# A change to a kernel

A Trainium2 kernel in Tile. Each change is traced through the code before it is run; then its result is given, and at the end why.

## The inputs

From the reference program:

~~~python
D_MODEL = 1024
BATCH = 1
SEQ = 1024
DEPTH = 1
D_MIX = D_MODEL
D_SGU = D_MIX // 2
SGU_GROUPS = 4
SGU_GROUP_DIM = D_SGU // SGU_GROUPS
CHUNK = 128
N_HEADS = 8
HEAD_DIM = (D_MIX - D_SGU) // N_HEADS
N_KV_HEADS = 2
GQA_GROUP = N_HEADS // N_KV_HEADS
ROT_DIM = HEAD_DIM // 4
ROPE_THETA = 500000.0
IDX_HEADS = 8
IDX_DIM = 64
TOPK_MAX = 256
Q_BLOCK = 128
D_FF = 4 * D_MODEL
EPS = 1e-6
COL_SIZES = (D_SGU, D_SGU,
             N_HEADS * HEAD_DIM,
             N_KV_HEADS * HEAD_DIM,
             N_KV_HEADS * HEAD_DIM,
             IDX_HEADS * IDX_DIM,
             IDX_DIM,
             IDX_HEADS)
D_IN = sum(COL_SIZES)
kernel_name = "hybrid_sgu_dsa_block"
_first_inputs = setup_inputs
_narrow_inputs = setup_inputs
~~~

The reference program's inputs, by name, type and shape:

~~~text
x: float32 [1, 1024, 1024]
c: float32 [1, 1024]
positions: int32 [1, 1024]
w_ada: float32 [1, 1024, 6144]
b_ada: float32 [1, 6144]
g_pre_mix: float32 [1, 1024]
w_in: float32 [1, 1024, 2376]
g_sgu_v: float32 [1, 512]
w_spatial: float32 [1, 4, 128, 128]
b_spatial: float32 [1, 4, 128]
g_out_sgu: float32 [1, 512]
g_out_attn: float32 [1, 512]
w_out: float32 [1, 1024, 1024]
g_post_mix: float32 [1, 1024]
g_pre_ffn: float32 [1, 1024]
w_ff1: float32 [1, 1024, 4096]
w_ff2: float32 [1, 4096, 1024]
g_post_ffn: float32 [1, 1024]
~~~

## The kernel

This version passes the check below.

~~~python
import math
from contextlib import ExitStack
import concourse.bass as bass
import concourse.tile as tile
from concourse import mybir
from concourse._compat import with_exitstack
from concourse.masks import make_identity
F32 = mybir.dt.float32
F32R = mybir.dt.float32r
BF = mybir.dt.bfloat16
I32 = mybir.dt.int32
AF = mybir.ActivationFunctionType
OP = mybir.AluOpType
PSUM = bass.MemoryType.PSUM
P = 128
S = 1024
D = 1024
NB = 8
KD = 8
DFF = 4096
EPS = 1e-6
TOPK = 256
NEG = -3.0e38
BIG = float(2.0 ** 100)
SGN = -2147483648
INV_FREQ = [float.fromhex(h) for h in (
    "0x1.0000000000000p+0", "0x1.8d275e0000000p-3", "0x1.3411900000000p-5", "0x1.ddee9c0000000p-8",
    "0x1.72ba440000000p-10", "0x1.1f91f00000000p-12", "0x1.be21880000000p-15", "0x1.5a0f4e0000000p-17")]
C_U, C_V, C_Q, C_K, C_VAL, C_QI, C_KI = 0, 512, 1024, 1536, 1664, 1792, 2304
@with_exitstack
def trunk(ctx, tc, x, c, positions, w_ada, b_ada, g_pre_mix, w_in, g_sgu_v, w_spatial, b_spatial,
          g_out_sgu, g_out_attn, w_out, g_post_mix, g_pre_ffn, w_ff1, w_ff2, g_post_ffn, out, dbg=None):
    nc = tc.nc
    V, A, G, T = nc.vector, nc.scalar, nc.gpsimd, nc.tensor
    x2d = x[0]
    out2d = out[0]
    w_ada, w_in, w_out, w1, w2, w_sp = w_ada[0], w_in[0], w_out[0], w_ff1[0], w_ff2[0], w_spatial[0]
    uid = [0]
    def nm(s):
        uid[0] += 1
        return f"{s}_{uid[0]}"
    def bcast_rows(src, n, parts=P):
        return bass.AP(tensor=src.tensor, offset=src.offset, ap=[[0, parts], [1, n]])
    def rows(src, r0, n):
        return bass.AP(tensor=src.tensor, offset=src.offset + r0 * P, ap=[[P, n], [1, P]])
    cst = ctx.enter_context(tc.tile_pool(name="cst", bufs=1))
    hm = ctx.enter_context(tc.tile_pool(name="hm", bufs=2))
    wp = ctx.enter_context(tc.tile_pool(name="wp", bufs=12))
    rp = ctx.enter_context(tc.tile_pool(name="rp", bufs=2))
    ps = ctx.enter_context(tc.tile_pool(name="ps", bufs=2, space=PSUM))
    def p_mm():
        return ps.tile([P, 512], F32, tag="mm", name=nm("mm"))
    def p_tr():
        return ps.tile([P, 512], F32, tag="tr", name=nm("tr"), bufs=3)
    def p_lg():
        return ps.tile([P, 512], F32, tag="lg", name=nm("lg"), bufs=3)
    def ct(shape, dt, name):
        return cst.tile(shape, dt, tag=name, name=name)
    def push(name, side="left"):
        st = ExitStack()
        return st, st.enter_context(tc.tile_pool(name=name, bufs=1, side=side, reuse_waits="tile"))
    def stage(n):
        tc.cur_priority = n * 100000
    def after(ins, prev):
        if prev is not None:
            tc.add_manual_dep(ins.ins, prev.ins.name,
                              mybir.DependencyInfo(mybir.DependencyClass.NoSync, mybir.DependencyReason.DATA),
                              reason="one activation table at a time")
    stage(1)
    ident = ct([P, P], F32, "ident")
    make_identity(nc, ident)
    ones = ct([P, 1], F32, "ones")
    V.memset(ones, 1.0)
    mhalf = ct([P, 8], F32, "mhalf")
    V.memset(mhalf, -0.5)
    def rstd_of(dst, ss, n):
        w = ss.shape[-1]
        V.tensor_scalar(dst, ss, 1.0 / n, EPS, op0=OP.mult, op1=OP.add)
        G.tensor_tensor(dst, dst, mhalf[:, :w], op=OP.pow)
    mid_stack, mid = push("mid")
    KS = mid.tile([P, 2, S], F32R, name="KS")
    VV = mid.tile([P, NB, 2, 64], F32, name="VV")
    boff = [P * (b * (b + 1) // 2) for b in range(NB)]
    soff = {b: boff[b] - boff[2] for b in range(2, NB)}
    o0_dram = nc.dram_tensor("o0_scratch", [S, 512], F32, kind="Internal").ap()
    ya_dram = nc.dram_tensor("ya_scratch", [S, 512], F32, kind="Internal").ap()
    b_stack, bp = push("bp", "right")
    BI = bp.tile([P, P * 36], BF, name="BI")
    k_stack, kp = push("kp", "right")
    KI = kp.tile([P, S], F32R, name="KI")
    t0_stack, t0 = push("t0")
    crow = t0.tile([8, P], F32, name="crow")
    nc.scalar.dma_start(crow, rows(c, 0, 8))
    NR = 92
    rtile = t0.tile([NR, P], F32, name="rtile")
    posr = t0.tile([8, P], I32, name="posr")
    XT = {}
    def load_x(j):
        XT[j] = wp.tile([P, D], F32, tag="w", name=nm("x"))
        nc.sync.dma_start(XT[j], x2d[j * P:(j + 1) * P, :])
    ADB = [hm.tile([P, KD, 1024], F32, tag="hm", name=nm("ada")) for _ in range(2)]
    def load_ada(g, ks):
        for k in ks:
            nc.sync.dma_start(ADB[k // 4][:, 2 * (k % 4) + g], w_ada[k * P:(k + 1) * P, g * 1024:(g + 1) * 1024])
    load_ada(0, range(3))
    nc.scalar.dma_start(posr, rows(positions, 0, 8))
    for r0, src, off, n in ((0, g_pre_mix, 0, 8), (8, b_ada, 0, 48), (56, g_pre_ffn, 0, 8), (64, g_out_sgu, 0, 4),
                            (68, g_out_attn, 0, 4), (72, b_spatial, 0, 4), (76, g_post_mix, 0, 8),
                            (84, g_post_ffn, 0, 8)):
        nc.scalar.dma_start(rtile[r0:r0 + n], rows(src, off, n))
    load_ada(0, range(3, KD))
    for i in range(4):
        load_x(i)
        load_ada(1, range(2 * i, 2 * i + 2))
    pc = p_tr()
    T.transpose(pc[:, :8], crow, ident[:8, :8])
    sig = ct([P, 8], F32, "sig")
    A.activation(sig, pc[:, :8], AF.Sigmoid)
    cact = ct([P, 8], F32, "cact")
    V.tensor_tensor(cact, pc[:, :8], sig, op=OP.mult)
    cols = ct([P, NR], F32, "cols")
    pcol = p_tr()
    T.transpose(pcol[:, :NR], rtile, ident[:NR, :NR])
    V.tensor_copy(cols, pcol[:, :NR])
    posf = t0.tile([8, P], F32, name="posf")
    V.tensor_copy(posf, posr)
    pp = p_tr()
    T.transpose(pp[:, :8], posf, ident[:8, :8])
    ang = t0.tile([P, 8, 8], F32, name="ang")
    for f in range(8):
        V.tensor_scalar(ang[:, :, f], pp[:, :8], INV_FREQ[f], None, op0=OP.mult)
    CS = ct([P, 2, 8, 16], F32, "CS")
    MAGIC = 1.5 * 2.0 ** 23
    c1, c2 = 6.28125, 2029.0 / 2.0 ** 20
    c3 = 2 * math.pi - c1 - c2
    for i, (turn, add) in enumerate(((0.25, math.pi / 2), (0.0, 0.0))):
        n_ = t0.tile([P, 64], F32, name=nm("n"))
        a_ = ang.rearrange("p a b -> p (a b)")
        V.tensor_scalar(n_, a_, 1.0 / (2 * math.pi), turn, op0=OP.mult, op1=OP.add)
        V.tensor_scalar(n_, n_, MAGIC, None, op0=OP.add)
        V.tensor_scalar(n_, n_, MAGIC, None, op0=OP.subtract)
        r_ = t0.tile([P, 64], F32, name=nm("r"))
        V.scalar_tensor_tensor(r_, n_, -c1, a_, op0=OP.mult, op1=OP.add)
        V.scalar_tensor_tensor(r_, n_, -c2, r_, op0=OP.mult, op1=OP.add)
        V.scalar_tensor_tensor(r_, n_, -c3, r_, op0=OP.mult, op1=OP.add)
        if add:
            V.tensor_scalar(r_, r_, add, None, op0=OP.add)
        V.tensor_scalar(r_, r_, 3.1415925, -3.1415925, op0=OP.min, op1=OP.max)
        r3 = r_.rearrange("p (a b) -> p a b", a=8)
        for w in range(2):
            A.activation(CS[:, i, :, w * 8:w * 8 + 8], r3, AF.Sin)
    accs = [t0.tile([P, 1024], F32, tag="adacc", name=nm("adacc"), bufs=2) for _ in range(2)]
    for g, acc in enumerate(accs):
        for k in range(KD):
            t = ADB[k // 4][:, 2 * (k % 4) + g]
            if k == 0:
                V.tensor_scalar(acc, t, cact[:, 0:1], None, op0=OP.mult)
            else:
                V.scalar_tensor_tensor(acc, t, cact[:, k:k + 1], acc, op0=OP.mult, op1=OP.add)
    def ada_cols(dst, accs):
        p = p_mm()
        n = 0
        for acc in accs:
            for e in range(acc.shape[-1] // P):
                T.matmul(p[:, n:n + 1], acc[:, e * P:(e + 1) * P], ones, start=True, stop=True)
                n += 1
        V.tensor_copy(dst, p[:, :n])
    mod1 = ct([P, 16], F32, "mod1")
    for g in range(2):
        ada_cols(mod1[:, g * 8:g * 8 + 8], (accs[g],))
    G1 = ct([P, 8], F32, "G1")
    SH1 = ct([P, 8], F32, "SH1")
    V.tensor_tensor(SH1, mod1[:, 0:8], cols[:, 8:16], op=OP.add)
    V.scalar_tensor_tensor(G1, mod1[:, 8:16], 1.0, cols[:, 16:24], op0=OP.add, op1=OP.add)
    V.tensor_tensor(G1, G1, cols[:, 0:8], op=OP.mult)
    def load_w(src, k0, parts, scale=None, nk=2, vec=False, tile_of=None):
        n = sum(q[2] for q in parts)
        r = rp.tile([P, nk, 512], F32, tag="raw", name=nm("raw"))
        for at, col, w in parts:
            nc.sync.dma_start(r[:, :, at:at + w],
                              src[k0 * P:(k0 + nk) * P, col:col + w].rearrange("(k p) n -> p k n", p=P))
        res = []
        for i in range(nk):
            t = tile_of(k0 + i) if tile_of else wp.tile([P, 2, 512], F32R, tag="w", name=nm("w"))
            split_w(t[:, 0, :n], t[:, 1, :n], r[:, i, :n], None if scale is None else scale[:, k0 + i:k0 + i + 1], vec)
            res.append(t)
        return res
    def split_w(hi, lo, r, scale, vec=False):
        if scale is None:
            if vec:
                V.tensor_copy(hi, r)
            else:
                A.activation(hi, r, AF.Copy)
            G.tensor_tensor(lo, r, hi.bitcast(F32), op=OP.subtract)
        else:
            A.activation(hi, r, AF.Copy, scale=scale)
            V.scalar_tensor_tensor(lo, r, scale, hi.bitcast(F32), op0=OP.mult, op1=OP.subtract)
    def w_chunk(src, parts, scale=None, vec=False, tile_of=None):
        res = []
        for k0 in range(0, KD, 2):
            res += load_w(src, k0, parts, scale, vec=vec, tile_of=tile_of)
        return res
    xT = [t0.tile([P, KD, 512], F32, tag="xT", name=nm("xT"), bufs=2) for _ in range(2)]
    hT = [hm.tile([P, 2, KD, 512], F32R, tag="hm", name=nm("hT")) for _ in range(2)]
    ssx = ct([P, 8], F32, "ssx")
    rsx = ct([P, 8], F32, "rsx")
    def pre_norm(j):
        if j not in XT:
            load_x(j)
        xt = XT[j]
        jk = t0.tile([P, 1024], BF, tag="jk", name=nm("jk"), bufs=1)
        A.activation(jk, xt, AF.Square, accum_out=ssx[:, j:j + 1])
        rstd_of(rsx[:, j:j + 1], ssx[:, j:j + 1], D)
        if j < 4:
            A.activation(xt, xt, AF.Copy, scale=rsx[:, j:j + 1])
        else:
            V.tensor_scalar(xt, xt, rsx[:, j:j + 1], None, op0=OP.mult)
        for half in range(2):
            p = p_tr()
            for i in range(4):
                k = half * 4 + i
                T.transpose(p[:, i * P:(i + 1) * P], xt[:, k * P:(k + 1) * P], ident)
            dst = xT[j // 4][:, half * 4:half * 4 + 4, (j % 4) * P:(j % 4 + 1) * P]
            if j < 4 or half == 0:
                A.activation(dst, p.rearrange("p (k t) -> p k t", k=4), AF.Copy)
            else:
                V.tensor_copy(dst, p.rearrange("p (k t) -> p k t", k=4))
    def modulate(hh):
        for k in range(KD):
            g, sh = G1[:, k:k + 1], SH1[:, k:k + 1]
            f = t0.tile([P, 512], F32, tag="hf", name=nm("hf"), bufs=2)
            V.tensor_scalar(f, xT[hh][:, k], g, sh, op0=OP.mult, op1=OP.add)
            hi = hT[hh][:, 0, k]
            A.activation(hi, xT[hh][:, k], AF.Identity, scale=g, bias=sh)
            (G if k % 4 == 3 else V).tensor_tensor(hT[hh][:, 1, k], f, hi.bitcast(F32), op=OP.subtract)
    def proj(p, j, wt, n):
        h, t = hT[j // 4], (j % 4) * P
        for k in range(KD):
            lh, ll = h[:, 0, k, t:t + P], h[:, 1, k, t:t + P]
            T.matmul(p[:, :n], lh, wt[k][:, 0, :n], start=k == 0, stop=False)
            T.matmul(p[:, :n], lh, wt[k][:, 1, :n], start=False, stop=False)
            T.matmul(p[:, :n], ll, wt[k][:, 0, :n], start=False, stop=k == KD - 1)
    def rope(t, j, nh, pool):
        q = t.rearrange("p (h e) -> p h e", h=nh)[:, :, 0:16]
        a = pool.tile([P, 8, 16], F32, tag="ropea", name=nm("ra"), bufs=1)[:, :nh]
        b = pool.tile([P, 8, 16], F32, tag="ropeb", name=nm("rb"), bufs=1)[:, :nh]
        cb = CS[:, 0, j, None, :].to_broadcast([P, nh, 16])
        sb = CS[:, 1, j, None, :].to_broadcast([P, nh, 16])
        G.tensor_tensor(a, q, cb, op=OP.mult)
        G.tensor_tensor(b, q, sb, op=OP.mult)
        G.tensor_tensor(q[:, :, 0:8], a[:, :, 0:8], b[:, :, 8:16], op=OP.subtract)
        G.tensor_tensor(q[:, :, 8:16], a[:, :, 8:16], b[:, :, 0:8], op=OP.add)
    def dup_T(p, t, heads):
        for i, h in enumerate(heads):
            T.transpose(p[:, i * P:(i + 1) * P], t[:, h].rearrange("p w e -> p (w e)"), ident)
    WI = ct([P, NB, 8], F32, "WI")
    wC1 = w_chunk(w_in, [(0, C_K, 128), (128, C_KI, 72), (200, C_VAL, 128)], vec=True)
    for j in range(NB):
        pre_norm(j)
    stage(2)
    modulate(0)
    for j in range(NB):
        if j == 2:
            modulate(1)
        p = p_mm()
        proj(p, j, wC1, 328)
        kv = t0.tile([P, 3, 2, 64], F32, tag="kv", name=nm("kv"), bufs=2)
        A.activation(kv, p[:, :192].rearrange("p (h e) -> p h e", h=3)[:, :, None, :].to_broadcast([P, 3, 2, 64]), AF.Copy)
        A.activation(WI[:, j], p[:, 192:200], AF.Copy, scale=float(8.0 ** -0.5) * 0.125)
        vv = p[:, 200:328].rearrange("p (h e) -> p h e", h=2)
        A.activation(VV[:, j], vv, AF.Copy)
        rope(kv.rearrange("p h w e -> p (h w e)"), j, 6, kp)
        pt = p_tr()
        dup_T(pt, kv, range(3))
        s = slice(j * P, (j + 1) * P)
        pt3 = pt[:, :384].rearrange("p (h t) -> p h t", h=3)
        A.activation(KS[:, :, s], pt3[:, 0:2], AF.Copy)
        A.activation(KI[:, s], pt3[:, 2], AF.Copy)
        V.tensor_tensor(KS[64:128, :, s], pt3[64:128, 0:2], KS[64:128, :, s].bitcast(F32), op=OP.subtract)
        V.tensor_tensor(KI[64:128, s], pt3[64:128, 2], KI[64:128, s].bitcast(F32), op=OP.subtract)
    def q_stack(pool, q, grp, qs):
        qd = pool.tile([P, 4, 2, 64], F32, tag="qd", name=nm("qd"), bufs=1)
        qv = q[:, grp * 256:grp * 256 + 256].rearrange("p (h e) -> p h e", h=4)
        G.tensor_copy(qd, qv[:, :, None, :].to_broadcast([P, 4, 2, 64]))
        pt = p_tr()
        dup_T(pt, qd, range(4))
        A.activation(qs[:, 0], pt, AF.Copy)
        V.tensor_tensor(qs[:, 1], pt, qs[:, 0].bitcast(F32), op=OP.subtract)
        return qs
    def chunks(n):
        m = -(-n // 512)
        return [(i * (n // m), n // m) for i in range(m)]
    t0_stack.close()
    sc_stack, scp = push("scp")
    SC = scp.tile([P, P * 33], F32, name="SC")
    u_stack, up = push("up")
    gvb = up.tile([P, 512], F32, name="gvb")
    nc.sync.dma_start(gvb, bcast_rows(g_sgu_v, 512))
    wsp = wp.tile([P, 4, P], F32, tag="w", name="wsp")
    nc.sync.dma_start(wsp, w_sp.rearrange("g t s -> t g s"))
    G.affine_select(out=wsp, in_=wsp, compare_op=OP.is_ge, fill=0.0, base=0, pattern=[[0, 4], [-1, P]],
                    channel_multiplier=1)
    WM = up.tile([P, 4, P], F32, name="WM")
    pw = p_tr()
    for g in range(4):
        T.transpose(pw[:, g * P:(g + 1) * P], wsp[:, g, :], ident)
    A.activation(WM.rearrange("p a b -> p (a b)"), pw, AF.Copy)
    G.memset(BI[:, :boff[2]], 0.0)
    for b in range(2):
        e = boff[b + 1]
        G.affine_select(out=BI[:, e - P:e], in_=BI[:, e - P:e], compare_op=OP.is_ge, fill=-BIG, base=0,
                        pattern=[[-1, P]], channel_multiplier=1)
    i_stack, ip = push("ip", "right")
    stage(3)
    wC0 = w_chunk(w_in, [(0, C_QI, 512)])
    QI = {}
    IB = (7, 6, 5, 4, 3, 2)
    def qi_proj(b):
        p = p_mm()
        proj(p, b, wC0, 512)
        QI[b] = ip.tile([P, 512], F32, tag="qi", name=nm("qi"), bufs=3)
        A.activation(QI[b], p, AF.Copy)
        rope(QI[b], b, 8, kp)
    def index(b):
        n = P * (b + 1)
        sc = SC[:, soff[b]:soff[b] + n]
        ch = chunks(n)
        for grp in range(2):
            qs = q_stack(ip, QI[b], grp, ip.tile([P, 2, 512], F32R, tag="qs", name=nm("qs"), bufs=2))
            for h4 in range(4):
                h = grp * 4 + h4
                r = ip.tile([P, 1024], F32, tag="relu", name=nm("relu"), bufs=2)
                for c0, w in ch:
                    pl = p_lg()
                    for q in range(2):
                        T.matmul(pl[:, :w], qs[:, q, h4 * P:(h4 + 1) * P], KI[:, c0:c0 + w], start=q == 0, stop=q == 1)
                    A.activation(r[:, c0:c0 + w], pl[:, :w], AF.Relu)
                if h == 0:
                    V.tensor_scalar(sc, r[:, :n], WI[:, b, h:h + 1], None, op0=OP.mult)
                else:
                    V.scalar_tensor_tensor(sc, r[:, :n], WI[:, b, h:h + 1], sc, op0=OP.mult, op1=OP.add)
        G.affine_select(out=sc[:, n - P:], in_=sc[:, n - P:], compare_op=OP.is_ge, fill=NEG, base=0,
                        pattern=[[-1, P]], channel_multiplier=1)
    for i, b in enumerate(IB):
        if i == 0:
            qi_proj(IB[0])
            qi_proj(IB[1])
            qi_proj(IB[2])
        elif i + 2 < len(IB):
            qi_proj(IB[i + 2])
        index(b)
    i_stack.close()
    k_stack.close()
    q_st, qp = push("qp", "right")
    p2_stack, p2 = push("p2", "right")
    mod2 = ct([P, 32], F32, "mod2")
    def ada_sum(g):
        acc = wp.tile([P, 1024], F32, tag="w", name=nm("adacc"))
        for k in range(KD):
            t = wp.tile([P, 1024], F32, tag="w", name=nm("ada"))
            nc.sync.dma_start(t, w_ada[k * P:(k + 1) * P, g * 1024:g * 1024 + 1024])
            if k == 0:
                V.tensor_scalar(acc, t, cact[:, 0:1], None, op0=OP.mult)
            else:
                V.scalar_tensor_tensor(acc, t, cact[:, k:k + 1], acc, op0=OP.mult, op1=OP.add)
        return acc
    G2 = ct([P, 8], F32, "G2")
    SH2 = ct([P, 8], F32, "SH2")
    gate = ct([P, 2, 8], F32, "gate")
    ADA = {}
    def ada_use(g):
        m = mod2[:, (g - 2) * 8:(g - 2) * 8 + 8]
        ada_cols(m, (ADA[g],))
        if g == 3:
            V.tensor_tensor(SH2, m, cols[:, 32:40], op=OP.add)
        elif g == 4:
            V.scalar_tensor_tensor(G2, m, 1.0, cols[:, 40:48], op0=OP.add, op1=OP.add)
            V.tensor_tensor(G2, G2, cols[:, 56:64], op=OP.mult)
        else:
            i, b0, g0 = (0, 24, 76) if g == 2 else (1, 48, 84)
            V.tensor_tensor(gate[:, i], m, cols[:, b0:b0 + 8], op=OP.add)
            V.tensor_tensor(gate[:, i], gate[:, i], cols[:, g0:g0 + 8], op=OP.mult)
    def gate_rows(dst, i):
        for hh in range(2):
            p = p_tr()
            for k in range(4):
                T.matmul(p[:, k * P:(k + 1) * P], gate[:, i, hh * 4 + k:hh * 4 + k + 1].to_broadcast([P, P]), ident,
                         start=True, stop=True)
            A.activation(dst[:, hh * 512:hh * 512 + 512], p, AF.Copy)
    stage(4)
    ssv = ct([P, NB, 4], F32, "ssv")
    ssa = ct([P, NB, 2], F32, "ssa")
    def gating(cc, j, p):
        uv = up.tile([P, 512], F32, tag="uv", name=nm("uv"), bufs=2)
        ge = A.activation(uv, p, AF.Gelu_apprx_tanh)
        vn = up.tile([P, 2, P], F32, tag="vn", name=nm("vn"), bufs=2)
        ss = ssv[:, j, 2 * cc:2 * cc + 2]
        for i in range(2):
            v = uv[:, 256 + i * P:256 + (i + 1) * P]
            V.tensor_tensor_reduce(vn[:, i], v, v, scale=1.0, scalar=0.0, op0=OP.mult, op1=OP.add,
                                   accum_out=ss[:, i:i + 1])
        rstd_of(ss, ss, P)
        G.tensor_tensor(vn.rearrange("p a b -> p (a b)"), uv[:, 256:], gvb[:, cc * 256:cc * 256 + 256], op=OP.mult)
        pg = p_mm()
        ya = up.tile([P, 2, P], F32, tag="ya", name=nm("ya"), bufs=2)
        for i in range(2):
            g = 2 * cc + i
            v = uv[:, 256 + i * P:256 + (i + 1) * P]
            G.tensor_scalar(vn[:, i], vn[:, i], ss[:, i:i + 1], None, op0=OP.mult)
            T.matmul(pg[:, i * P:(i + 1) * P], WM[:, g], vn[:, i], start=True, stop=True)
            V.scalar_tensor_tensor(ya[:, i], pg[:, i * P:(i + 1) * P], cols[:, 72 + g:73 + g],
                                   uv[:, i * P:(i + 1) * P], op0=OP.add, op1=OP.mult)
        A.activation(vn.rearrange("p a b -> p (a b)"), ya.rearrange("p a b -> p (a b)"), AF.Square,
                     accum_out=ssa[:, j, cc:cc + 1])
        nc.sync.dma_start(ya_dram[j * P:(j + 1) * P, 256 * cc:256 * cc + 256], ya.rearrange("p a b -> p (a b)"))
        return ge
    pend = []
    for cc in range(2):
        wt = w_chunk(w_in, [(0, C_U + 256 * cc, 256), (256, C_V + 256 * cc, 256)])
        for j in range(NB):
            p = p_mm()
            proj(p, j, wt, 512)
            pend.append((cc, j, p))
            if len(pend) > 1:
                gating(*pend.pop(0))
    last_gelu = gating(*pend.pop(0))
    wQ = w_chunk(w_in, [(0, C_Q, 512)])
    QT = {}
    OB = (0, 1, 7, 6, 5, 4, 3, 2)
    def q_proj(b):
        p = p_mm()
        proj(p, b, wQ, 512)
        QT[b] = qp.tile([P, 512], F32, tag="q", name=nm("q"), bufs=8)
        A.activation(QT[b], p, AF.Copy)
        rope(QT[b], b, 8, qp)
    for b in OB:
        q_proj(b)
    stage(5)
    def junk(b):
        return BI[:, boff[b]:boff[b] + P * (b + 1)]
    groups = [([6, 7], {6}), ([4, 5], {5}), ([2, 3], {3})]
    GT = []
    for gi, (bs, on_act) in enumerate(groups):
        n = len(bs)
        cnt = ct([P, n], F32, f"cnt{gi}")
        sg = ct([P, n], F32, f"sg{gi}")
        kk = ct([P, n], F32, f"kk{gi}")
        kd = ct([P, n], F32, f"kd{gi}")
        th = ct([P, n], I32, f"th{gi}")
        dd = ct([P, n], I32, f"dd{gi}")
        GT.append((cnt, sg, kk, kd, th, dd))
    def score(b):
        return SC[:, soff[b]:soff[b] + P * (b + 1)]
    def count_d(b, thr, dst):
        V.tensor_scalar(junk(b), score(b), thr, None, op0=OP.is_ge, op1=OP.add, accum_out=dst)
    def select(gi):
        bs, on_act = groups[gi]
        cnt, sg, kk, kd, th, dd = GT[gi]
        for i, b in enumerate(bs):
            n = P * (b + 1)
            count_d(b, 0.0, cnt[:, i:i + 1])
            V.tensor_scalar(sg[:, i:i + 1], cnt[:, i:i + 1], TOPK - 0.5, 2.0, op0=OP.is_ge, op1=OP.mult)
            V.tensor_scalar(sg[:, i:i + 1], sg[:, i:i + 1], 1.0, None, op0=OP.subtract)
            a = (2 * TOPK - 1 - n) / 2.0
            V.tensor_scalar(kd[:, i:i + 1], sg[:, i:i + 1], a, n - TOPK + 1 + a, op0=OP.mult, op1=OP.add)
            if b in on_act:
                V.tensor_scalar(kk[:, i:i + 1], kd[:, i:i + 1], 2.0, -n - 1.5, op0=OP.mult, op1=OP.add)
            else:
                V.tensor_copy(kk[:, i:i + 1], kd[:, i:i + 1])
            V.memset(th[:, i:i + 1], (1 << 30) | (SGN if b in on_act else 0))
            V.tensor_scalar(score(b), score(b), sg[:, i:i + 1], None, op0=OP.mult)
        for bit in range(30, -1, -1):
            for i, b in enumerate(bs):
                t = th[:, i:i + 1].bitcast(F32)
                if b in on_act:
                    A.activation(junk(b), score(b), AF.Sign, bias=t, scale=1.0, accum_out=cnt[:, i:i + 1])
                else:
                    count_d(b, t, cnt[:, i:i + 1])
            V.tensor_tensor(dd, cnt, kk, op=OP.is_lt)
            V.scalar_tensor_tensor(th, dd, bit, th, op0=OP.logical_shift_left, op1=OP.bitwise_xor)
            if bit:
                V.tensor_scalar(th, th, 1 << (bit - 1), None, op0=OP.bitwise_or)
        n = len(bs)
        lo = ct([P, n], I32, f"lo{gi}")
        hi = ct([P, n], I32, f"hi{gi}")
        cy = ct([P, n], I32, f"cy{gi}")
        V.tensor_scalar(th, th, 0x7FFFFFFF, None, op0=OP.bitwise_and)
        V.tensor_scalar(lo, th, 0xFFF, None, op0=OP.bitwise_and)
        V.tensor_scalar(hi, th, 12, None, op0=OP.logical_shift_right)
        V.tensor_scalar(cy, lo, 4095, None, op0=OP.is_equal)
        V.tensor_tensor(hi, hi, cy, op=OP.add)
        V.tensor_scalar(lo, lo, 1, None, op0=OP.add)
        V.tensor_scalar(lo, lo, 0xFFF, None, op0=OP.bitwise_and)
        V.scalar_tensor_tensor(hi, hi, 12, lo, op0=OP.logical_shift_left, op1=OP.bitwise_or)
        for i, b in enumerate(bs):
            if b not in on_act:
                continue
            s = slice(i, i + 1)
            count_d(b, hi[:, s].bitcast(F32), cnt[:, s])
            V.tensor_tensor(dd[:, s], cnt[:, s], kd[:, s], op=OP.is_ge)
            V.copy_predicated(th[:, s], dd[:, s], hi[:, s])
        tf = ct([P, n], F32, f"tf{gi}")
        V.tensor_tensor(tf, th.bitcast(F32), sg, op=OP.mult)
        for i, b in enumerate(bs):
            w = P * (b + 1)
            s = slice(i, i + 1)
            sc = score(b)
            V.tensor_scalar(sc, sc, sg[:, s], None, op0=OP.mult)
            lt = BI[:, boff[b]:boff[b] + w]
            eq = up.tile([P, 1024], BF, tag="uv", name=nm("eq"), bufs=2)[:, :w]
            V.tensor_scalar(lt, sc, tf[:, s], None, op0=OP.is_lt, op1=OP.add, accum_out=cnt[:, s])
            V.tensor_scalar(eq, sc, tf[:, s], BIG, op0=OP.is_equal, op1=OP.mult)
            V.tensor_tensor_scan(sc, eq, eq, 0.0, op0=OP.add, op1=OP.max)
            V.tensor_scalar(cnt[:, s], cnt[:, s], float(TOPK - w), BIG, op0=OP.add, op1=OP.mult)
            V.tensor_tensor(cnt[:, s], cnt[:, s], sc[:, w - 1:w], op=OP.add)
            V.scalar_tensor_tensor(eq, sc, cnt[:, s], eq, op0=OP.is_gt, op1=OP.mult)
            V.scalar_tensor_tensor(lt, lt, -BIG, eq, op0=OP.mult, op1=OP.subtract)
    tc.cur_priority = 250000
    select(0)
    tc.cur_priority = 350000
    select(1)
    tc.cur_priority = 360000
    select(2)
    u_stack.close()
    sc_stack.close()
    stage(6)
    o_stack, op_ = push("op")
    gout = cols[:, 64:72]
    sso = ct([P, NB, 2], F32, "sso")
    mT = {}
    rsa = ct([P, NB], F32, "rsa")
    ssb = ct([P, NB], F32, "ssb")
    rsb = ct([P, NB], F32, "rsb")
    mxs = ct([P, 2, NB, 8], F32, "mxs")
    sms = ct([P, NB, 8], F32, "sms")
    def merge_T(j, half, src):
        h, t = j // 4, (j % 4) * P
        if h not in mT:
            mT[h] = hm.tile([P, 2, KD, 512], F32R, tag="hm", name=nm("mT"))
        p = p_tr()
        for i in range(4):
            T.transpose(p[:, i * P:(i + 1) * P], src[:, i * P:(i + 1) * P], ident)
        p4 = p.rearrange("p (k t) -> p k t", k=4)
        hi = mT[h][:, 0, half * 4:half * 4 + 4, t:t + P]
        A.activation(hi, p4, AF.Copy)
        V.tensor_tensor(mT[h][:, 1, half * 4:half * 4 + 4, t:t + P], p4, hi.bitcast(F32), op=OP.subtract)
    units = [(b, grp, pair) for b in OB for grp in range(2) for pair in range(2)]
    QS, LT, YB, PO, FM = {}, {}, {}, {}, {}
    def logits(u):
        b, grp, pair = units[u]
        ch = chunks(P * (b + 1))
        bias = BI[:, boff[b]:boff[b] + P * (b + 1)]
        for h2 in range(2):
            h4 = pair * 2 + h2
            h = grp * 4 + h4
            L = wp.tile([P, 1024], F32, tag="w", name=nm("L"))[:, :P * (b + 1)]
            top = 3e38
            for i, (c0, cw) in enumerate(ch):
                pl = p_lg()[:, :cw]
                for q in range(2):
                    T.matmul(pl, QS[b, grp][:, q, h4 * P:(h4 + 1) * P], KS[:, grp, c0:c0 + cw], start=q == 0, stop=q == 1)
                V.tensor_tensor_reduce(L[:, c0:c0 + cw], pl, bias[:, c0:c0 + cw], scale=-0.125, scalar=top,
                                       op0=OP.add, op1=OP.min, accum_out=mxs[:, i, b, h:h + 1])
                top = mxs[:, i, b, h:h + 1]
            ex = A.activation(L, L, AF.Exp, scale=-1.0, bias=top, accum_out=sms[:, b, h:h + 1])
            after(ex, last_gelu)
            LT[u, h2] = L
    def values(u):
        b, grp, pair = units[u]
        ns = b + 1
        if pair == 0:
            PO[b, grp] = p_mm()
        po = PO[b, grp]
        for s0 in range(0, ns, 2):
            cnt_s = min(2, ns - s0)
            pt = probs_T(u, s0, cnt_s)
            e = p2.tile([P, 512], F32, tag="pT", name=nm("pT"), bufs=3)
            wd = cnt_s * 256
            A.activation(e[:, :wd], pt[:, :wd], AF.Copy)
            for si in range(cnt_s):
                for h2 in range(2):
                    o = (pair * 2 + h2) * 64
                    first = pair == 0 and s0 + si + h2 == 0
                    mm = T.matmul(po[:, o:o + 64], e[:, (si * 2 + h2) * P:(si * 2 + h2 + 1) * P], VV[:, s0 + si, grp],
                                  start=first, stop=pair == 1 and s0 + si == ns - 1 and h2 == 1)
                    if first:
                        FM[b, grp] = mm
                    else:
                        after(mm, FM[b, grp])
        if pair == 1:
            normed(yb_of(b)[:, grp * 256:grp * 256 + 256].rearrange("p (h e) -> p h e", h=4),
                   po[:, :256].rearrange("p (h e) -> p h e", h=4), b, grp * 4, 4)
    def probs_T(u, s0, cnt_s):
        pt = p_tr()
        for si in range(cnt_s):
            for h2 in range(2):
                T.transpose(pt[:, (si * 2 + h2) * P:(si * 2 + h2 + 1) * P],
                            LT[u, h2][:, (s0 + si) * P:(s0 + si + 1) * P], ident)
        return pt
    def yb_of(b):
        if b not in YB:
            YB[b] = p2.tile([P, 512], F32, tag="yb", name=nm("yb"), bufs=3)
        return YB[b]
    def normed(dst, src, b, h, n):
        V.reciprocal(sms[:, b, h:h + n], sms[:, b, h:h + n])
        V.tensor_tensor(dst, src, sms[:, b, h:h + n, None].to_broadcast([P, n, 64]), op=OP.mult)
    def finish(b):
        yb = YB[b]
        jb = p2.tile([P, 512], BF, tag="jb", name=nm("jb"), bufs=2)
        A.activation(jb, yb, AF.Square, accum_out=ssb[:, b:b + 1])
        rstd_of(rsb[:, b:b + 1], ssb[:, b:b + 1], 512)
        V.tensor_scalar(yb, yb, rsb[:, b:b + 1], None, op0=OP.mult)
        merge_T(b, 1, yb)
    def finish_a(b):
        ya = p2.tile([P, 512], F32, tag="yb", name=nm("ya"), bufs=3)
        nc.sync.dma_start(ya, ya_dram[b * P:(b + 1) * P, :])
        V.tensor_tensor(rsa[:, b:b + 1], ssa[:, b, 0:1], ssa[:, b, 1:2], op=OP.add)
        rstd_of(rsa[:, b:b + 1], rsa[:, b:b + 1], 512)
        V.tensor_scalar(ya, ya, rsa[:, b:b + 1], None, op0=OP.mult)
        merge_T(b, 0, ya)
    def stack_for(u):
        if u < len(units) and units[u][2] == 0:
            b, grp, _ = units[u]
            QS[b, grp] = q_stack(p2, QT[b], grp, wp.tile([P, 2, 512], F32R, tag="w", name=nm("qs")))
    def oproj(p, j, wt):
        h, t = mT[j // 4], (j % 4) * P
        for k in range(KD):
            lh, ll = h[:, 0, k, t:t + P], h[:, 1, k, t:t + P]
            T.matmul(p, lh, wt[k][:, 0], start=k == 0, stop=False)
            T.matmul(p, lh, wt[k][:, 1], start=False, stop=False)
            T.matmul(p, ll, wt[k][:, 0], start=False, stop=k == KD - 1)
    def oproj0(j):
        p = p_mm()
        oproj(p, j, WO[0])
        o0 = p2.tile([P, 512], F32, tag="yb", name=nm("o0"), bufs=3)
        A.activation(o0, p, AF.Copy)
        jk = p2.tile([P, 512], BF, tag="jb", name=nm("jk"), bufs=2)
        A.activation(jk, o0, AF.Square, accum_out=sso[:, j, 0:1])
        nc.sync.dma_start(o0_dram[j * P:(j + 1) * P, :], o0)
    WO = {}
    def wo_tile(k):
        if k < 6:
            return op_.tile([P, 2, 512], F32R, tag="wo", name=nm("wo"), bufs=6)
        return wp.tile([P, 2, 512], F32R, tag="w", name=nm("wo"))
    stack_for(0)
    logits(0)
    stack_for(2)
    for u, (b, grp, pair) in enumerate(units):
        if u + 1 < len(units):
            logits(u + 1)
        values(u)
        stack_for(u + 3)
        if u % 4 == 2:
            finish_a(b)
        if u in (20, 24, 28):
            ada_use(u // 4 - 3)
        if u in (16, 20, 24):
            ADA[u // 4 - 2] = ada_sum(u // 4 - 2)
        if u % 4 == 0 and u:
            finish(OB[u // 4 - 1])
        if u == 14:
            WO[0] = w_chunk(w_out, [(0, 0, 512)], gout, tile_of=wo_tile)
        if u >= 19 and u % 2:
            oproj0(OB[(u - 19) // 2])
    finish(OB[-1])
    oproj0(OB[-1])
    o_stack.close()
    p2_stack.close()
    q_st.close()
    b_stack.close()
    mid_stack.close()
    stage(8)
    late = ctx.enter_context(tc.tile_pool(name="late", bufs=1, reuse_waits="tile"))
    g2b = late.tile([P, D], F32, name="g2b")
    fa_stack, fa = push("fa")
    TT2 = fa.tile([P, 2, 4, 512], F32R, name="TT2")
    TT3 = fa.tile([P, 2, 4, 512], F32R, name="TT3")
    fc_stack, fc = push("fc")
    l2_stack, l2 = push("l2")
    g1b = l2.tile([P, D], F32, name="g1b")
    gate_rows(g1b, 0)
    def split(hi, lo, src, eng):
        A.activation(hi, src, AF.Copy)
        eng.tensor_tensor(lo, src, hi.bitcast(F32), op=OP.subtract)
    rso = ct([P, NB], F32, "rso")
    ss2 = ct([P, NB], F32, "ss2")
    rs2 = ct([P, NB], F32, "rs2")
    HB = {}
    def h2_block(j, y):
        t = (j % 4) * P
        hh = j // 4
        if hh not in HB:
            HB[hh] = hm.tile([P, 2, KD, 512], F32R, tag="hm", name=nm("hb"))
        f = l2.tile([P, KD, P], F32, tag="x1", name=nm("f"), bufs=3)
        for half in range(2):
            ks = slice(half * 4, half * 4 + 4)
            p = p_tr()
            for i in range(4):
                k = half * 4 + i
                T.transpose(p[:, i * P:(i + 1) * P], y[:, k * P:(k + 1) * P], ident)
            if half == 0:
                for i in range(4):
                    A.activation(f[:, i, :], p[:, i * P:(i + 1) * P], AF.Identity, scale=G2[:, i:i + 1],
                                 bias=SH2[:, i:i + 1])
            else:
                V.tensor_tensor(f[:, ks], p.rearrange("p (k t) -> p k t", k=4), G2[:, ks, None].to_broadcast([P, 4, P]),
                                op=OP.mult)
                G.tensor_tensor(f[:, ks], f[:, ks], SH2[:, ks, None].to_broadcast([P, 4, P]), op=OP.add)
        tk = slice(t, t + P)
        if hh == 0:
            for half in range(2):
                ks = slice(half * 4, half * 4 + 4)
                split(HB[0][:, 0, ks, tk], HB[0][:, 1, ks, tk], f[:, ks], V)
            return
        b11 = [HB[0][:, q, 0:4, tk].bitcast(F32) for q in range(2)]
        t1 = l2.tile([P, 4, P], F32, tag="t1", name=nm("t1"), bufs=1)
        V.tensor_tensor(t1, f[:, 0:4], b11[0], op=OP.subtract)
        V.tensor_tensor(t1, t1, b11[1], op=OP.subtract)
        split(HB[1][:, 0, 0:4, tk], HB[1][:, 1, 0:4, tk], t1, V)
        split(HB[1][:, 0, 4:8, tk], HB[1][:, 1, 4:8, tk], f[:, 4:8], V)
        G.tensor_tensor(f[:, 0:4], f[:, 4:8], f[:, 0:4], op=OP.subtract)
        split(TT3[:, 0, :, tk], TT3[:, 1, :, tk], f[:, 0:4], V)
        G.tensor_tensor(f[:, 0:4], f[:, 0:4], b11[0], op=OP.add)
        G.tensor_tensor(f[:, 0:4], f[:, 0:4], b11[1], op=OP.add)
        split(TT2[:, 0, :, tk], TT2[:, 1, :, tk], f[:, 0:4], V)
    wo = w_chunk(w_out, [(0, 512, 512)], gout)
    for j in range(NB):
        xt = l2.tile([P, D], F32, tag="x", name=nm("x"), bufs=2)
        nc.sync.dma_start(xt, x2d[j * P:(j + 1) * P, :])
        o0 = l2.tile([P, 512], F32, tag="o0", name=nm("o0"), bufs=2)
        nc.sync.dma_start(o0, o0_dram[j * P:(j + 1) * P, :])
        p = p_mm()
        oproj(p, j, wo)
        jk = l2.tile([P, 1024], BF, tag="jk", name=nm("jk"), bufs=1)
        A.activation(jk[:, 0:512], p, AF.Square, accum_out=sso[:, j, 1:2])
        V.tensor_tensor(rso[:, j:j + 1], sso[:, j, 0:1], sso[:, j, 1:2], op=OP.add)
        rstd_of(rso[:, j:j + 1], rso[:, j:j + 1], D)
        x1 = l2.tile([P, D], F32, tag="x1", name=nm("x1"), bufs=3)
        V.scalar_tensor_tensor(x1[:, 0:512], o0, rso[:, j:j + 1], g1b[:, 0:512], op0=OP.mult, op1=OP.mult)
        V.scalar_tensor_tensor(x1[:, 512:], p, rso[:, j:j + 1], g1b[:, 512:], op0=OP.mult, op1=OP.mult)
        V.tensor_tensor(x1, x1, xt, op=OP.add)
        nc.sync.dma_start(out2d[j * P:(j + 1) * P, :], x1)
        jk2 = l2.tile([P, 1024], BF, tag="jk", name=nm("jk2"), bufs=1)
        A.activation(jk2, x1, AF.Square, accum_out=ss2[:, j:j + 1])
        rstd_of(rs2[:, j:j + 1], ss2[:, j:j + 1], D)
        V.tensor_scalar(xt, x1, rs2[:, j:j + 1], None, op0=OP.mult)
        h2_block(j, xt)
    l2_stack.close()
    stage(9)
    fd_stack, fd = push("fd")
    TT4 = fd.tile([P, 2, 4, 512], F32R, name="TT4")
    NP = DFF // (2 * P)
    f_dram = [nc.dram_tensor(f"f_scratch{i}", [P, S], F32, kind="Internal").ap() for i in range(2 * NP)]
    BANK = (p_lg, p_tr, p_mm, p_lg, p_tr, p_mm, p_lg, p_tr)
    nbank = [0]
    def bank():
        nbank[0] += 1
        return BANK[(nbank[0] - 1) % 8]()
    B11, B21 = (HB[0][:, :, i * 4:i * 4 + 4] for i in range(2))
    T1, B22 = (HB[1][:, :, i * 4:i * 4 + 4] for i in range(2))
    def ctile():
        return fc.tile([P, 512], F32, tag="c", name=nm("c"), bufs=6)
    def wtile():
        return wp.tile([P, 2, 4, P], F32R, tag="w", name=nm("w"))
    def load_w1(pi):
        r = []
        for kh in range(2):
            t = rp.tile([P, 4, 2 * P], F32, tag="raw", name=nm("raw"))
            nc.sync.dma_start(t, w1[kh * 512:(kh + 1) * 512, pi * 2 * P:(pi + 1) * 2 * P].rearrange(
                "(k p) n -> p k n", p=P))
            r.append(t)
        return {(fi, kh): r[kh][:, :, fi * P:(fi + 1) * P] for fi in range(2) for kh in range(2)}
    def wsplit(src, eng):
        t = wtile()
        split(t[:, 0], t[:, 1], src, eng)
        return t
    def product(p, a, b, start=True, stop=True):
        for k in range(4):
            T.matmul(p, a[:, 0, k], b[:, 0, k], start=start and k == 0, stop=False)
            T.matmul(p, a[:, 0, k], b[:, 1, k], start=False, stop=False)
            T.matmul(p, a[:, 1, k], b[:, 0, k], start=False, stop=stop and k == 3)
    def store_f(f, pi, fi, th):
        ft = 2 * pi + fi
        nc.scalar.dma_start(f_dram[ft][:, th * 512:(th + 1) * 512], f)
    def relu2(f, src):
        V.scalar_tensor_tensor(f, src, 0.0, src, op0=OP.max, op1=OP.mult)
    NF = 2
    part, AW = {}, {}
    for pi in range(NF):
        raw = load_w1(pi)
        AW[pi] = {key: wsplit(raw[key], G) for key in raw}
        for fi in range(2):
            p = bank()
            product(p, AW[pi][fi, 0], B11)
            part[pi, fi] = ctile()
            A.activation(part[pi, fi], p, AF.Copy)
            p = bank()
            product(p, AW[pi][fi, 1], B21)
            f = ctile()
            V.tensor_tensor(f, part[pi, fi], p, op=OP.add)
            relu2(f, f)
            store_f(f, pi, fi, 0)
    for pi in range(NF):
        for fi in range(2):
            p = bank()
            product(p, AW[pi][fi, 0], T1, stop=False)
            product(p, AW[pi][fi, 1], B22, start=False)
            f = part[pi, fi]
            V.tensor_tensor(f, f, p, op=OP.add)
            relu2(f, f)
            store_f(f, pi, fi, 1)
    for k in range(4):
        t = fd.tile([P, 512], F32, tag="s", name=nm("t4"), bufs=4)
        G.tensor_tensor(t, TT2[:, 0, k].bitcast(F32), TT2[:, 1, k].bitcast(F32), op=OP.add)
        G.tensor_tensor(t, t, B21[:, 0, k].bitcast(F32), op=OP.subtract)
        G.tensor_tensor(t, t, B21[:, 1, k].bitcast(F32), op=OP.subtract)
        split(TT4[:, 0, k], TT4[:, 1, k], t, V)
    def dtile():
        return fd.tile([P, 512], F32, tag="d", name=nm("d"), bufs=5)
    def stile():
        return fd.tile([P, 4, P], F32, tag="s", name=nm("s"), bufs=4)
    for pi in range(NF, NP):
        if pi == 5:
            ADA[5] = ada_sum(5)
        if pi == 8:
            ada_use(5)
            gate_rows(g2b, 1)
        raw = load_w1(pi)
        a11, a12, a21, a22 = raw[0, 0], raw[0, 1], raw[1, 0], raw[1, 1]
        w11 = wsplit(a11, G)
        s1 = stile()
        G.tensor_tensor(s1, a21, a22, op=OP.add)
        ws1 = wsplit(s1, V)
        w12 = wsplit(a12, V)
        s2 = stile()
        G.tensor_tensor(s2, s1, a11, op=OP.subtract)
        s4 = stile()
        G.tensor_tensor(s4, a12, s2, op=OP.subtract)
        ws4 = wsplit(s4, V)
        ws2 = wsplit(s2, G)
        s3 = stile()
        V.tensor_tensor(s3, a11, a21, op=OP.subtract)
        ws3 = wsplit(s3, V)
        w22 = wsplit(a22, G)
        last = pi == NP - 1
        order = (6, 7, 4, 1, 5, 2, 3) if last else (1, 5, 6, 7, 4, 2, 3)
        AB = {1: (w11, B11), 5: (ws1, T1), 6: (ws2, TT2), 7: (ws3, TT3), 4: (w22, TT4), 2: (w12, B21), 3: (ws4, B22)}
        pp_ = {}
        for i in order:
            pp_[i] = bank()
            product(pp_[i], *AB[i])
        p1, p5, u2, u3 = ctile(), ctile(), ctile(), ctile()
        A.activation(p1, pp_[1], AF.Copy)
        A.activation(p5, pp_[5], AF.Copy)
        V.tensor_tensor(u2, p1, pp_[6], op=OP.add)
        V.tensor_tensor(u3, u2, pp_[7], op=OP.add)
        f21, f22, f11, f12 = dtile(), dtile(), dtile(), dtile()
        V.tensor_tensor(f21, u3, pp_[4], op=OP.subtract)
        relu2(f21, f21)
        store_f(f21, pi, 1, 0)
        G.tensor_tensor(f22, u3, p5, op=OP.add)
        relu2(f22, f22)
        store_f(f22, pi, 1, 1)
        V.tensor_tensor(f11, p1, pp_[2], op=OP.add)
        relu2(f11, f11)
        store_f(f11, pi, 0, 0)
        G.tensor_tensor(u2, u2, p5, op=OP.add)
        V.tensor_tensor(f12, u2, pp_[3], op=OP.add)
        relu2(f12, f12)
        store_f(f12, pi, 0, 1)
    fd_stack.close()
    fc_stack.close()
    fa_stack.close()
    stage(10)
    fb = ctx.enter_context(tc.tile_pool(name="fb", bufs=1, reuse_waits="tile"))
    CC = hm.tile([P, 2, 4, 2, 512], F32, tag="hm", name=nm("cc"))
    XX = hm.tile([P, 4, 4, 512], F32, tag="hm", name=nm("xx"))
    TO = {2: lambda t: CC[:, 0, t, 0], 3: lambda t: CC[:, 0, t, 1], 4: lambda t: CC[:, 1, t, 0],
          7: lambda t: CC[:, 1, t, 1], 1: lambda t: XX[:, 0, t], 5: lambda t: XX[:, 1, t], 6: lambda t: XX[:, 2, t]}
    ssf = ct([P, NB], F32, "ssf")
    rsf = ct([P, NB], F32, "rsf")
    def load_pair(pi):
        a, b = {}, {}
        for fi in range(2):
            ft = 2 * pi + fi
            rf = fb.tile([P, 2, 512], F32, tag="rf", name=nm("rf"), bufs=8)
            nc.sync.dma_start(rf, f_dram[ft].rearrange("p (t n) -> p t n", t=2))
            rw = fb.tile([P, 2, 512], F32, tag="rw", name=nm("rw"), bufs=8)
            nc.sync.dma_start(rw, w2[ft * P:(ft + 1) * P, :].rearrange("p (t n) -> p t n", t=2))
            for i in range(2):
                a[i, fi] = rf[:, i]
                b[fi, i] = rw[:, i]
        return a, b
    def stile2():
        return fb.tile([P, 512], F32, tag="s", name=nm("s"), bufs=5)
    def fsplit(src, eng):
        t = wp.tile([P, 2, 512], F32R, tag="w", name=nm("w"))
        split(t[:, 0], t[:, 1], src, eng)
        return t
    def combine(o, x, y, op, eng):
        eng.tensor_tensor(o, x, y, op=op)
        return o
    GP = 2
    pairs = list(range(NP - 1))
    groups2 = [pairs[i:i + GP] for i in range(0, len(pairs), GP)]
    for gi, prs in enumerate(groups2):
        L = {pr: load_pair(pr) for pr in prs}
        St = {}
        for i in (1, 2, 5, 6, 3, 7, 4):
            ops = {}
            for pr in prs:
                a, b = L[pr]
                if i == 1:
                    x, y = a[0, 0], b[0, 0]
                elif i == 2:
                    x, y = a[0, 1], b[1, 0]
                elif i == 5:
                    x = combine(stile2(), a[1, 0], a[1, 1], OP.add, G)
                    y = combine(stile2(), b[0, 1], b[0, 0], OP.subtract, G)
                elif i == 6:
                    x = combine(St[5, pr][0], St[5, pr][0], a[0, 0], OP.subtract, V)
                    y = combine(St[5, pr][1], b[1, 1], St[5, pr][1], OP.subtract, V)
                elif i == 3:
                    x = combine(a[0, 1], a[0, 1], St[6, pr][0], OP.subtract, G)
                    y = b[1, 1]
                elif i == 4:
                    x = a[1, 1]
                    y = combine(b[1, 0], St[6, pr][1], b[1, 0], OP.subtract, G)
                else:
                    x = combine(a[0, 0], a[0, 0], a[1, 0], OP.subtract, V)
                    y = combine(b[0, 1], b[1, 1], b[0, 1], OP.subtract, G)
                St[i, pr] = (x, y)
                ops[pr] = (fsplit(x, V), fsplit(y, G))
            for t in range(4):
                p = bank()
                n = 0
                for pr in prs:
                    x, y = ops[pr]
                    for qa, qb in ((0, 0), (0, 1), (1, 0)):
                        T.matmul(p, x[:, qa, t * P:(t + 1) * P], y[:, qb], start=n == 0, stop=n == 3 * len(prs) - 1)
                        n += 1
                o = TO[i](t)
                if gi == 0:
                    A.activation(o, p, AF.Copy)
                else:
                    V.tensor_tensor(o, o, p, op=OP.add)
    for t in range(4):
        e = (V, G)[t % 2]
        o = {i: TO[i](t) for i in TO}
        e.tensor_tensor(o[2], o[2], o[1], op=OP.add)
        e.tensor_tensor(o[6], o[6], o[1], op=OP.add)
        e.tensor_tensor(o[7], o[7], o[6], op=OP.add)
        e.tensor_tensor(o[4], o[7], o[4], op=OP.subtract)
        e.tensor_tensor(o[7], o[7], o[5], op=OP.add)
        e.tensor_tensor(o[3], o[3], o[6], op=OP.add)
        e.tensor_tensor(o[3], o[3], o[5], op=OP.add)
    a, b = load_pair(NP - 1)
    fa_ = {key: fsplit(a[key], V) for key in a}
    fb_ = {key: fsplit(b[key], G) for key in b}
    for j in range(NB):
        th, t = j // 4, j % 4
        acc = CC[:, th, t].rearrange("p c n -> p (c n)")
        x1 = wp.tile([P, D], F32, tag="w", name=nm("x1"))
        nc.sync.dma_start(x1, out2d[j * P:(j + 1) * P, :])
        for dh in range(2):
            p = bank()
            n = 0
            for fi in range(2):
                x, y = fa_[th, fi], fb_[fi, dh]
                for qa, qb in ((0, 0), (0, 1), (1, 0)):
                    T.matmul(p, x[:, qa, t * P:(t + 1) * P], y[:, qb], start=n == 0, stop=n == 5)
                    n += 1
            V.tensor_tensor(CC[:, th, t, dh], CC[:, th, t, dh], p, op=OP.add)
        jk = fb.tile([P, 1024], BF, tag="jk", name=nm("jk"), bufs=1)
        A.activation(jk, acc, AF.Square, accum_out=ssf[:, j:j + 1])
        rstd_of(rsf[:, j:j + 1], ssf[:, j:j + 1], D)
        V.scalar_tensor_tensor(acc, acc, rsf[:, j:j + 1], g2b, op0=OP.mult, op1=OP.mult)
        V.tensor_tensor(acc, acc, x1, op=OP.add)
        nc.sync.dma_start(out2d[j * P:(j + 1) * P, :], acc)
_INS = ["x", "c", "positions", "w_ada", "b_ada", "g_pre_mix", "w_in", "g_sgu_v", "w_spatial", "b_spatial",
        "g_out_sgu", "g_out_attn", "w_out", "g_post_mix", "g_pre_ffn", "w_ff1", "w_ff2", "g_post_ffn"]
_OUTS = [((1, 1024, 1024), "float32")]
def kernel(**inputs):
    import numpy as _np
    import concourse.bacc as _bacc
    import concourse.tile as _tile
    from concourse import mybir as _mybir
    from concourse.bass_utils import run_bass_kernel_spmd as _run
    nc = _bacc.Bacc("TRN2", target_bir_lowering=False, num_devices=1)
    arrays, args = {}, []
    for name in _INS:
        a = _np.ascontiguousarray(inputs[name])
        arrays[f"in_{name}_dram"] = a
        args.append(nc.dram_tensor(f"in_{name}_dram", a.shape, _mybir.dt.from_np(a.dtype), kind="ExternalInput").ap())
    for i, (shape, dtype) in enumerate(_OUTS):
        dt = _mybir.dt.from_np(_np.dtype(dtype))
        args.append(nc.dram_tensor(f"out_{i}_dram", shape, dt, kind="ExternalOutput").ap())
    with _tile.TileContext(nc, schedule_with_timeline_sim=True) as tc:
        trunk(tc, *args)
    r = _run(nc, [arrays], core_ids=[0])
    return r.results[0]["out_0_dram"]
~~~

## The check

Each version is built for the chip and then run in the instruction-level simulator with its race detector on. The run must end, and the outputs must be finite and agree with the reference within bounds. A version can fail by a data race, a semaphore race, a deadlock, NaN or inf, wrong values, a read of memory that it has not written, or a refusal by the build. The simulator fills memory that was never written with NaN and refuses most reads of bytes that still belong to an earlier tile. Tile gives a tile its slot at its first write; tiles of one tag take their slots in the order in which the code first writes them, while other ready work may be reordered; a deadlock over slots is found when the kernel is built.

## Change 1, to the kernel above

~~~diff
--- before.py
+++ after.py
@@ -883,9 +883,9 @@
         a, b = {}, {}
         for fi in range(2):
             ft = 2 * pi + fi
-            rf = fb.tile([P, 2, 512], F32, tag="rf", name=nm("rf"), bufs=8)
+            rf = fb.tile([P, 2, 512], F32, tag="r", name=nm("rf"), bufs=16)
             nc.sync.dma_start(rf, f_dram[ft].rearrange("p (t n) -> p t n", t=2))
-            rw = fb.tile([P, 2, 512], F32, tag="rw", name=nm("rw"), bufs=8)
+            rw = fb.tile([P, 2, 512], F32, tag="r", name=nm("rw"), bufs=16)
             nc.sync.dma_start(rw, w2[ft * P:(ft + 1) * P, :].rearrange("p (t n) -> p t n", t=2))
             for i in range(2):
                 a[i, fi] = rf[:, i]
@@ -900,7 +900,7 @@
     def combine(o, x, y, op, eng):
         eng.tensor_tensor(o, x, y, op=op)
         return o
-    GP = 2
+    GP = 3
     pairs = list(range(NP - 1))
     groups2 = [pairs[i:i + GP] for i in range(0, len(pairs), GP)]
     for gi, prs in enumerate(groups2):
~~~

### Trace

1. The diff.
- Hunk 1: `rf` and `rw` in `load_pair` leave tags "rf" and "rw" (8 slots each) for one tag "r" with 16 slots in pool `fb`. Shape stays `[P, 2, 512]` F32.
- Hunk 2: `GP` goes from 2 to 3. This alters `groups2`, the matmul count per PSUM tile, and the live tiles of tags "r", "s" (`fb`, `bufs=5`) and "w" (`wp`, `bufs=12`).

2. Space. Each tile is 2 × 512 × 4 = 4096 bytes per partition. Before: 8 + 8 slots = 64 KiB. After: 16 slots = 64 KiB. No growth. No other tile in `fb` uses tag "r", and both names have the same size.

3. Groups. `NP = DFF // (2 * P)` = 16, so `pairs` = 0..14. With GP = 3 the groups are [0,1,2], [3,4,5], ..., [12,13,14]: five groups of three. Pair 15 is still handled after the loop. `gi == 0` still writes each `TO[i](t)` by copy before any add reads it.

4. Matmul flags. `start=n == 0, stop=n == 3 * len(prs) - 1` gives n = 0..8, with stop at 8. All nine write the whole 512-column tile `p`, so there is one group per bank and the flags follow `len(prs)`.

5. Tag "r". Does a group fit? `load_pair` writes 4 tiles per pair, in the order rf, rw, rf, rw. A group needs 12 of 16 slots. Group 1's first four loads take the spare slots, and the other eight wait on group 0's tiles. Group 0's readers need nothing from group 1's loads. This tag alone closes.

6. Tag "w". For each `i`, `ops[pr] = (fsplit(x, V), fsplit(y, G))` makes 2 tiles per pair, so 6 per step, all read by the t = 0..3 matmuls. 6 of 12 slots are enough, and the next step's six fit beside them.

7. Tag "s". `stile2` is `fb.tile([P, 512], F32, tag="s", name=nm("s"), bufs=5)`. It is called only at i = 5, twice per pair:
- `x = combine(stile2(), a[1, 0], a[1, 1], OP.add, G)`
- `y = combine(stile2(), b[0, 1], b[0, 0], OP.subtract, G)`

With GP = 2 this was 4 tiles against 5 slots. With GP = 3 the write order is x0, y0, x1, y1, x2, y2: six tiles against five slots. Can one of the first five be released before y2 is written?

8. Lifetime of x0. At i = 5 `fsplit` reads it. At i = 6, `combine(St[5, pr][0], St[5, pr][0], a[0, 0], OP.subtract, V)` rewrites it in place, and `fsplit` reads it again into a "w" tile. At i = 3, `combine(a[0, 1], a[0, 1], St[6, pr][0], OP.subtract, G)` is its last read. The y tiles live longer, until `St[6, pr][1]` is read at i = 4.

9. Could ready work be reordered to free x0? The accessors of x0 must all run without y2.
- The i = 3 combine needs only the i = 6 rewrite and `a[0, 1]`. It takes no new slot.
- The i = 6 `fsplit(x0)` needs a new "w" tile. Tiles of one tag are first written in code order.
- The code order of "w" is: i = 5 gives w(x0), w(y0), w(x1), w(y1), w(x2), w(y2); then i = 6 gives w(x0'), and so on.
- So `A.activation(hi, src, AF.Copy)` for w(x0') comes after the first write of w(y2).
- The first write of w(y2) reads y2, which has no slot.

Free "w" slots do not help, because the order binds, not the count.

10. The other four holders. y0, x1, y1 and x2 each have an i = 6 `fsplit` whose "w" tile stands later still in tag order than w(x0'). None can be released before w(y2) is written. No earlier "s" tile exists in `fb` for group 0. Tag "s" in `fd` belongs to another pool, already closed.

11. The cycle. y2 waits for an "s" slot. Each slot waits for its tile's release. Each release waits for an i = 6 split. Each such split waits, by tag order on "w", for w(y2). w(y2) waits for y2. The cycle closes in group 0 at i = 5, pair 2, whichever engine runs first.

12. Remaining places. The in-place combines on `a[0, 1]`, `a[0, 0]`, `b[0, 1]` and `b[1, 0]` are per pair and keep their order, so the algebra is the same. Only the split of the sum between PSUM and the SBUF adds moves, a rounding-level effect. `bank()` still takes one tile per t, each evacuated directly. The tail `load_pair(NP - 1)` takes 4 "r" tiles and 8 "w" tiles, with `x1` in the other 4. No new operand, engine or semaphore appears.

13. Weighing. Space, flags, tag "r" and the values close. The one fault is six live "s" tiles on five slots, made unavoidable by the write order of tag "w". It does not depend on the schedule. A deadlock over slots is found when the kernel is built, so the version should stop there, before any simulated access.

Verdict before the run: it deadlocks (chance of passing: 4 in 100).

### Result

The version deadlocked.

~~~text
DeadlockException: Deadlock detected!
Tile rf_1591_9043 (needed by I-9044, InstDMACopy from kernel.py::887) is waiting for a slot of tag 'r' of pool 'fb' (bufs=16); all of that tag's slots are held by rf_1499_8547, rf_1501_8551, rf_1503_8555, rf_1505_8559, rf_1507_8563, rf_1509_8567, rf_1587_9035, rf_1589_9039, rw_1500_8549, rw_1502_8553, rw_1504_8557, rw_1506_8561, rw_1508_8565, rw_1510_8569, rw_1588_9037, rw_1590_9041.
Tile s_1540_8717 (needed by I-8718, InstTensorTensor from kernel.py::901) is waiting for a slot of tag 's' of pool 'fb' (bufs=5); all of that tag's slots are held by s_1531_8695, s_1532_8697, s_1535_8705, s_1536_8707, s_1539_8715.
If the tiles on a line above must be live at the same time, raise bufs= for their tag or give some of them another tag.
  line 998, in kernel: with _tile.TileContext(nc, schedule_with_timeline_sim=True) as tc:
~~~

## Trying a fix

Step 11 found it: `s_1540_8717` is y2 of pair 2, and the five holders from `s_1531_8695` to `s_1539_8715` are x0 to x2. The "r" line only follows: twelve holders are group 0's, four group 1's. `GP = 3` needs six "s" slots.

~~~diff
--- before.py
+++ after.py
@@ -893,5 +893,5 @@
         return a, b
     def stile2():
-        return fb.tile([P, 512], F32, tag="s", name=nm("s"), bufs=5)
+        return fb.tile([P, 512], F32, tag="s", name=nm("s"), bufs=6)
     def fsplit(src, eng):
         t = wp.tile([P, 2, 512], F32R, tag="w", name=nm("w"))
~~~

Six slots hold all of a group's "s" tiles, so y2 is written, the i = 6 splits follow, and group 0 frees its "r" tiles. The risk is 2 KiB more per partition: `fb` becomes 64 + 12 + 2 = 78 KiB. The closed pools `fa`, `fc` and `fd` took 32 + 12 + 34 = 78 KiB beside the same outer pools, so it should fit. Three-pair sums in PSUM change only rounding. Chance of passing: 92 in 100.

The patched version passed the check.

The run confirms that six "s" slots close the wait, that the 2 KiB more per partition fits, and that the values stay within bounds. It is a simulated run; the patched version was not run on a chip. The patch cures the fault for the check and keeps `GP = 3` and tag "r" as changed. `bufs=6` stays a literal, to be recounted if `GP` rises again; no other place needs mending.

## Why change 1 failed

The rule that decides the case is the one that the check states: tiles of one tag are first written in code order, and a tile gets its slot at its first write. Free slots of tag "w" therefore cannot let a split of `i == 6` pass the last split of `i == 5`. Before the change, `GP = 2` asked for four tiles of tag "s" against five slots, so no `stile2()` tile of a group waited for another of that group.

On a chip. The build stops while the instructions are being ordered, so no program exists and nothing reaches a chip.

The trace in hindsight. Steps 7 to 11 decided it and hold. The message confirms step 7's count on tag "s" and step 5's count of 12 tiles plus four on tag "r"; the link through "w" comes from the code. The patched version keeps 16 "r" slots and passes, so that tag suffices and its wait was secondary.

To carry over. When a group size is raised in a Tile kernel, recount the tiles of each tag that are live together against that tag's `bufs`, including constants the diff leaves untouched. Test whether an early release is blocked by the write order of another tag.
